# Attention by head pairs: four probability buffers, paired value matmuls and evacuations, re-packed scratch buffers and later layer-norm row loads

A Trainium2 kernel in raw Bass, reviewed for correctness before it was run.

## The reference

~~~python
import math
import jax, jax.numpy as jnp
from jax import lax
import numpy as np
D_MODEL = 1024
BATCH = 1
SEQ = 512
DEPTH = 1
D_ATTN = 512
HEAD_DIM = 64
N_ATTN_HEADS = D_ATTN // HEAD_DIM
D_CONV = D_MODEL - D_ATTN
N_CONV_GROUPS = D_CONV // 64
CONV_WIDTH = 3
Q_BLOCK = 128
D_IN_PROJ = 3 * D_ATTN + 3 * D_CONV
N_GROUPS = 4
EXPERTS_PER_GROUP = 8
N_EXPERTS = N_GROUPS * EXPERTS_PER_GROUP
TOP_K_IN_GROUP = 2
D_EXPERT = 256
DEEPNORM_ALPHA = (2.0 * DEPTH) ** 0.25
DEEPNORM_BETA = (8.0 * DEPTH) ** -0.25
N_ADA = 6
LN_EPS = 1e-5
kernel_name = "hybrid_stickbreak_shortconv_hmoe_deepnorm_adaln"
def _layer_norm(x, g, b):
    xf = x.astype(jnp.float32)
    mu = jnp.mean(xf, axis=-1, keepdims=True)
    var = jnp.mean(jnp.square(xf - mu), axis=-1, keepdims=True)
    y = (xf - mu) * lax.rsqrt(var + LN_EPS)
    return (y * g.astype(jnp.float32) + b.astype(jnp.float32)).astype(x.dtype)
def _stick_breaking_attention(q, k, v):
    seq = q.shape[2]
    scale = HEAD_DIM ** -0.5
    outs = []
    for blk in range(seq // Q_BLOCK):
        start = blk * Q_BLOCK
        end = start + Q_BLOCK
        qb = q[:, :, start:end].astype(jnp.float32)
        kb = k[:, :, :end].astype(jnp.float32)
        vb = v[:, :, :end]
        z = jnp.einsum('bhqd,bhkd->bhqk', qb, kb) * scale
        t_pos = start + jnp.arange(Q_BLOCK)
        s_pos = jnp.arange(end)
        causal = s_pos[None, :] < t_pos[:, None]
        log_stay = jnp.where(causal, jax.nn.log_sigmoid(-z), 0.0)
        log_stay_after = lax.cumsum(log_stay, axis=3, reverse=True) - log_stay
        a = jnp.where(causal, jnp.exp(jax.nn.log_sigmoid(z) + log_stay_after), 0.0)
        outs.append(jnp.einsum('bhqk,bhkd->bhqd', a.astype(vb.dtype), vb))
    return jnp.concatenate(outs, axis=2)
def _causal_depthwise_conv(u, w):
    seq = u.shape[1]
    up = jnp.pad(u, ((0, 0), (CONV_WIDTH - 1, 0), (0, 0)))
    return sum(w[kk][None, None, :] * up[:, kk:kk + seq] for kk in range(CONV_WIDTH))
def _hierarchical_moe(h, w_rg, b_rg, w_re, b_re, w_gate, w_up, w_down):
    t = h.shape[0]
    hf = h.astype(jnp.float32)
    group_logits = hf @ w_rg.astype(jnp.float32) + b_rg.astype(jnp.float32)
    group_probs = jax.nn.softmax(group_logits, axis=-1)
    g_prob, g_idx = lax.top_k(group_probs, 1)
    exp_logits = (hf @ w_re.astype(jnp.float32) + b_re.astype(jnp.float32))
    exp_logits = exp_logits.reshape(t, N_GROUPS, EXPERTS_PER_GROUP)
    sel_logits = jnp.take_along_axis(exp_logits, g_idx[:, :, None], axis=1)[:, 0]
    sel_probs = jax.nn.softmax(sel_logits, axis=-1)
    top_p, top_i = lax.top_k(sel_probs, TOP_K_IN_GROUP)
    top_w = top_p / jnp.sum(top_p, axis=-1, keepdims=True) * g_prob
    in_group = jnp.sum(jax.nn.one_hot(top_i, EXPERTS_PER_GROUP, dtype=jnp.float32)
                       * top_w[:, :, None], axis=1)
    combine = jax.nn.one_hot(g_idx[:, 0], N_GROUPS, dtype=jnp.float32)[:, :, None] \
        * in_group[:, None, :]
    combine = combine.astype(h.dtype)
    w_gate = w_gate.reshape(N_GROUPS, EXPERTS_PER_GROUP, D_MODEL, D_EXPERT)
    w_up = w_up.reshape(N_GROUPS, EXPERTS_PER_GROUP, D_MODEL, D_EXPERT)
    w_down = w_down.reshape(N_GROUPS, EXPERTS_PER_GROUP, D_EXPERT, D_MODEL)
    y = jnp.zeros_like(h)
    for g in range(N_GROUPS):
        hid = jax.nn.silu(jnp.einsum('td,edf->tef', h, w_gate[g])) \
            * jnp.einsum('td,edf->tef', h, w_up[g])
        y = y + jnp.einsum('tef,te,efd->td', hid, combine[:, g], w_down[g])
    return y
def setup_inputs(seed: int = 0) -> dict:
    key = jax.random.key(seed)
    ks = jax.random.split(key, 20)
    f32 = jnp.float32
    d = D_MODEL
    x = jax.random.normal(ks[0], (BATCH, SEQ, d), f32)
    c = jax.random.normal(ks[1], (BATCH, d), f32)
    w_ada = jax.random.normal(ks[2], (DEPTH, d, N_ADA * d), f32) * (0.1 * d ** -0.5)
    ada_noise = 0.01 * jax.random.normal(ks[3], (DEPTH, N_ADA, d), f32)
    gate_bias = jnp.array([0.0, 0.0, 1.0, 0.0, 0.0, 1.0], f32)[None, :, None]
    b_ada = (ada_noise + gate_bias).reshape(DEPTH, N_ADA * d)
    w_in = jax.random.normal(ks[4], (DEPTH, d, D_IN_PROJ), f32) * d ** -0.5
    conv_w = jax.random.normal(ks[5], (DEPTH, CONV_WIDTH, D_CONV), f32) * CONV_WIDTH ** -0.5
    w_out = jax.random.normal(ks[6], (DEPTH, d, d), f32) * (d ** -0.5 * DEEPNORM_BETA)
    ln1_g = 1.0 + 0.01 * jax.random.normal(ks[7], (DEPTH, d), f32)
    ln1_b = 0.01 * jax.random.normal(ks[8], (DEPTH, d), f32)
    w_router_group = jax.random.normal(ks[9], (DEPTH, d, N_GROUPS), f32) * d ** -0.5
    b_router_group = 0.01 * jax.random.normal(ks[10], (DEPTH, N_GROUPS), f32)
    w_router_expert = jax.random.normal(ks[11], (DEPTH, d, N_EXPERTS), f32) * d ** -0.5
    b_router_expert = 0.01 * jax.random.normal(ks[12], (DEPTH, N_EXPERTS), f32)
    w_gate = jax.random.normal(ks[13], (DEPTH, N_EXPERTS, d, D_EXPERT), f32) * d ** -0.5
    w_up = jax.random.normal(ks[14], (DEPTH, N_EXPERTS, d, D_EXPERT), f32) * d ** -0.5
    w_down = jax.random.normal(ks[15], (DEPTH, N_EXPERTS, D_EXPERT, d), f32) \
        * (D_EXPERT ** -0.5 * DEEPNORM_BETA)
    ln2_g = 1.0 + 0.01 * jax.random.normal(ks[16], (DEPTH, d), f32)
    ln2_b = 0.01 * jax.random.normal(ks[17], (DEPTH, d), f32)
    return {"x": x, "c": c, "w_ada": w_ada, "b_ada": b_ada, "w_in": w_in,
            "conv_w": conv_w, "w_out": w_out, "ln1_g": ln1_g, "ln1_b": ln1_b,
            "w_router_group": w_router_group, "b_router_group": b_router_group,
            "w_router_expert": w_router_expert, "b_router_expert": b_router_expert,
            "w_gate": w_gate, "w_up": w_up, "w_down": w_down,
            "ln2_g": ln2_g, "ln2_b": ln2_b}
def reference(x, c, w_ada, b_ada, w_in, conv_w, w_out, ln1_g, ln1_b,
              w_router_group, b_router_group, w_router_expert, b_router_expert,
              w_gate, w_up, w_down, ln2_g, ln2_b):
    bsz, seq, d = x.shape
    for l in range(DEPTH):
        ada = (jax.nn.silu(c) @ w_ada[l] + b_ada[l]).reshape(bsz, N_ADA, d)
        shift1, scale1, gate1, shift2, scale2, gate2 = [ada[:, i][:, None, :] for i in range(N_ADA)]
        h = x * (1.0 + scale1) + shift1
        proj = h @ w_in[l]
        q, k, v, cb, cc, cx = jnp.split(
            proj, np.cumsum([D_ATTN, D_ATTN, D_ATTN, D_CONV, D_CONV]).tolist(), axis=-1)
        to_heads = lambda t: t.reshape(bsz, seq, N_ATTN_HEADS, HEAD_DIM).transpose(0, 2, 1, 3)
        attn = _stick_breaking_attention(to_heads(q), to_heads(k), to_heads(v))
        attn = attn.transpose(0, 2, 1, 3).reshape(bsz, seq, D_ATTN)
        conv = cb * _causal_depthwise_conv(cc * cx, conv_w[l])
        mix = jnp.concatenate([attn, conv], axis=-1) @ w_out[l]
        x = _layer_norm(DEEPNORM_ALPHA * x + gate1 * mix, ln1_g[l], ln1_b[l])
        h2 = (x * (1.0 + scale2) + shift2).reshape(bsz * seq, d)
        moe = _hierarchical_moe(h2, w_router_group[l], b_router_group[l],
                                w_router_expert[l], b_router_expert[l],
                                w_gate[l], w_up[l], w_down[l]).reshape(bsz, seq, d)
        x = _layer_norm(DEEPNORM_ALPHA * x + gate2 * moe, ln2_g[l], ln2_b[l])
    return x
_drawn_inputs = setup_inputs
def setup_inputs(seed=0):
    import zlib
    import numpy as np
    out = dict(_drawn_inputs(seed))
    spreads = {}
    factors = {'ln1_g': 4.21,
     'ln1_b': 4.394,
     'b_router_group': 8.0,
     'b_router_expert': 7.73,
     'ln2_g': 5.714,
     'ln2_b': 5.744}
    for name, (base, spread) in spreads.items():
        noise = np.random.default_rng([zlib.crc32(name.encode()), seed]).standard_normal(out[name].shape)
        drawn = base * np.exp(spread * noise) if base else spread * noise
        out[name] = __import__('jax').numpy.asarray(drawn.astype(out[name].dtype))
    for name, factor in factors.items():
        out[name] = (out[name] * factor).astype(out[name].dtype)
    return out
~~~

## The kernel before

This version passed the check below.

Parts that the change does not touch are left out, as marked.

~~~python
from contextlib import ExitStack
import concourse.bass as bass
from concourse import mybir
F32 = mybir.dt.float32
BF16 = mybir.dt.bfloat16
I32 = mybir.dt.int32
ALU = mybir.AluOpType
ACT = mybir.ActivationFunctionType
AX = mybir.AxisListType.X
P = 128
D = 1024
T = 512
KC = D // P
TC = T // P
DA = 512
HD = 64
NH = DA // HD
NF = DA // P
CONV_W = 3
NG, EPG = 4, 8
NE = NG * EPG
FE = 256
NADA = 6
EPS = 1e-5
ALPHA = 2.0 ** 0.25
BIG = 1e30
SLOTS = 64
HALF = NE // 2
NPAIR = NE // 2
NOVB = 16
NOVP = NOVB // 2
NCOL = NPAIR + NOVP
RING = 3
LAST0 = (NPAIR + RING - 1) // RING
SKIP = 4096
CW = 256
NSTG = 4
NADACH = NADA * D // CW
ADA1 = 2 * D // CW
ADA_PE = 5
ADA_FIRST = [0, 5, 1, 2, 6, 3, 4, 7]
Q, K_, V_, CB, CC, CX = (n * DA // CW for n in range(6))
W_ORDER = [Q, Q + 1, K_, K_ + 1, V_, V_ + 1, CC, CX, CB, CC + 1, CX + 1, CB + 1]
def stage_order():
    seq = [("ada", i) for i in ADA_FIRST]
    rest = list(range(ADA1, NADACH))
    for n, w in enumerate(W_ORDER):
        seq.append(("w", w))
        take = 2 if n < 6 else 1
        seq += [("ada", rest.pop(0)) for _ in range(min(take, len(rest)))]
    return seq
SEQ = stage_order()
CONV_OUT = [(kind, f) for g in range(2) for kind in ("cc", "cx", "cb") for f in (2 * g, 2 * g + 1)]
CONV_AT = [0, 2, 4, 5, 7, 8, 10, 11, 12]
NOWHERE = 1024
OVT = 256
DIAG, OFF0, OFF2, OFF1, ZW = 0, 512, 896, 1024, 1280
def layer_kernel(nc, x, c, w_ada, b_ada, w_in, conv_w, w_out, ln1_g, ln1_b, w_router_group,
                 b_router_group, w_router_expert, b_router_expert, w_gate, w_up, w_down,
                 ln2_g, ln2_b, out):
    ctx = ExitStack()
    with ctx:
# ... lines 63 to 65 left out
        def sem(name):
            return ctx.enter_context(nc.semaphore(name))
        KB = 1024
        EXP_B = 24 * KB
        w_gu = [[at(f"w_gu{u}{e}", [P, 2, KC, FE], (2 * u + e) * EXP_B) for e in range(2)] for u in range(RING)]
        w_dn = [[at(f"w_dn{u}{e}", [P, 2, D], (2 * u + e) * EXP_B + 16 * KB) for e in range(2)] for u in range(RING)]
        PAIR1, PAIR2, REST = 48 * KB, 96 * KB, 144 * KB
        stage = [at(f"stage{n}", [P, KC, CW], n * 8 * KB) for n in range(NSTG)]
        acc_rows = at("acc_rows", [P, 4 * D], 32 * KB)
        qz = at("qz", [P, NH, T], PAIR1)
        kT = at("kT", [P, NF, T], PAIR1 + 16 * KB)
        v = at("v", [P, TC, DA], PAIR1 + 24 * KB)
        expo = [at(f"expo{n}", [P, ZW], o) for n, o in enumerate((PAIR1 + 32 * KB, PAIR1 + 37 * KB, REST + 48 * KB))]
        acc_cols = at("acc_cols", [P, ADA_PE * CW], PAIR1 + 32 * KB)
        conv_rows = at("conv_rows", [P, P], PAIR1 + 42 * KB)
        suffix = [at(f"suffix{n}", [P, 3 * P], PAIR1 + 42 * KB + n * 1536) for n in range(2)]
        u_conv = [at("u_conv0", [P, T], PAIR1 + 45 * KB), at("u_conv1", [P, T], PAIR2 + 46 * KB)]
        b24 = at("b24", [P, CW], PAIR1 + 47 * KB)
        wo = at("wo", [P, KC, D], PAIR2)
        softp = [at(f"softp{n}", [P, ZW], PAIR2 + 32 * KB + n * 5 * KB) for n in range(2)]
        cc_sb = [at(f"cc_sb{n}", [P, T], PAIR2 + 42 * KB + n * 2 * KB) for n in range(2)]
        h2nat = at("h2nat", [P, D], PAIR2 + 32 * KB)
        h2p = [at(f"h2p{n}", [P, D], PAIR2 + (36 + 4 * n) * KB) for n in range(2)]
        h2T = at("h2T", [P, KC, P], PAIR2 + 44 * KB)
        xs = at("xs", [P, TC, D], REST)
        hT = at("hT", [P, KC, T], REST + 16 * KB)
        rows = [at(f"rows_{n}", [P, D], REST + (16 + 4 * k) * KB) for k, n in enumerate(("gate1", "a2", "b2", "gate2"))]
        gate1r, a2r, b2r, gate2r = rows
        ysb = [at(f"ysb{n}", [P, D], REST + (16 + 4 * n) * KB) for n in range(RING)]
        mixT = at("mixT", [P, KC, T], REST + 32 * KB)
        xT = [at(f"xT{n}", [P, KC, P], REST + (32 + 4 * n) * KB) for n in range(RING)]
        xg = [at(f"xg{n}", [P, D], REST + (44 + 4 * n) * KB) for n in range(RING)]
        g1r = at("g1r", [P, D], REST + 48 * KB)
        b1r = at("b1r", [P, D], REST + 52 * KB)
        y_tok = [at(f"y_tok{i}", [P, 2, D], PAIR1 + i * 8 * KB) for i in range(TC)]
        g2r = at("g2r", [P, D], PAIR2)
        bb2r = at("bb2r", [P, D], PAIR2 + 4 * KB)
        small = [REST + 56 * KB]
        def sm(name, shape, dt=F32):
            n = 1
# ... lines 106 to 138 left out
        assert base + small[0] <= nc.sbuf_usable_end, (small[0], nc.sbuf_usable_end - base)
        hidT = [at("hidT0", [P, P], REST + 56 * KB + 512), at("hidT1", [P, P], REST + 56 * KB + 1024)]
        rt = [REST + 20 * KB]
        def rtm(name, shape, dt=F32):
            n = 1
# ... lines 144 to 146 left out
            rt[0] += n * (2 if dt == BF16 else 4)
            assert rt[0] <= REST + 28 * KB
            return at(name, shape, o, dt)
        lg = rtm("lg", [P, TC, NG + NE])
# ... lines 151 to 161 left out
        ps = ctx.enter_context(nc.psum_tensor("ps", [P, 8, 512], F32))
        flat = ps.rearrange("p b n -> p (b n)")
        h2_dram = nc.dram_tensor("h2_dram", [T, D], F32, kind="Internal").ap()
        y_dram = nc.dram_tensor("y_dram", [2 * T, D], F32, kind="Internal").ap()
# ... lines 166 to 185 left out
        sp_done, sp_masked, suf_done, tri_done = sem("sp_done"), sem("sp_masked"), sem("suf_done"), sem("tri_done")
        prob_done, prob_masked, av_done, av_ev = sem("prob_done"), sem("prob_masked"), sem("av_done"), sem("av_ev")
        row_done, row_ev, rows_ready, scaled = sem("row_done"), sem("row_ev"), sem("rows_ready"), sem("scaled")
        out_done, mixg_done, var_done, rstd_done = sem("out_done"), sem("mixg_done"), sem("var_done"), sem("rstd_done")
# ... lines 190 to 209 left out
        PROJ_USED = [2, 4, 6, 8, 12, 16]
        w_at = {("w", w): n for n, w in enumerate(W_ORDER)}
        stage_at = {what: n for n, what in enumerate(SEQ)}
        def landed(eng, what):
            n = stage_at[what]
            eng.wait_ge(ld_stage[n % NSTG], 16 * (n // NSTG + 1))
            return stage[n % NSTG]
        def released(eng, what):
            if what[0] == "ada" and ADA_PE <= what[1] < ADA1:
                eng.wait_ge(ada_pe_done, what[1] - ADA_PE + 1)
            elif what[0] == "ada":
# ... lines 221 to 223 left out
            else:
                eng.wait_ge(conv_done, 2 * (w_at[what] - 5))
        def zbank(h):
            return flat[:, (h % 2) * 1536:(h % 2) * 1536 + ZW]
        def expert_weights(which, ex):
            w = which[0, bass.ds(ex, 1)]
# ... lines 230 to 232 left out
        def _(sp):
            for n, (kind, i) in enumerate(SEQ):
                if n >= NSTG:
                    released(sp, SEQ[n - NSTG])
                src = w_ada[0].rearrange("(p k) n -> p k n", k=KC) if kind == "ada" else \
                    w_in[0].rearrange("(k p) n -> p k n", p=P)
                sp.dma_start(stage[n % NSTG][:], src[:, :, w_cols(i)]).then_inc(ld_stage[n % NSTG], 16)
            sp.dma_start(wo[:], w_out[0].rearrange("(k p) n -> p k n", p=P)).then_inc(ld_wo, 16)
            def load_gu(u, e, ex):
                for g, w in enumerate((w_gate, w_up)):
                    src = w[0, bass.ds(ex, 1)].rearrange("o (p k) f -> p (o k) f", k=KC)
                    sp.dma_start(w_gu[u][e][:, g], src).then_inc(ld_gu[u][e], 16)
            def load_dn(u, e, ex):
                src = w_down[0, bass.ds(ex, 1)].rearrange("o (a p) n -> p (o a) n", p=P)
                sp.dma_start(w_dn[u][e][:], src).then_inc(ld_dn[u][e], 16)
            sp.wait_ge(row_done, 8)
            for j in range(RING):
                if j == 1:
                    sp.wait_ge(av_done, NH)
                    sp.wait_ge(conv_ev, len(CONV_OUT))
                if j == 2:
                    sp.wait_ge(out_done, TC)
                for e in range(2):
                    if (j, e) == (2, 1):
                        sp.wait_ge(logit_done, TC)
                        for n in range(2):
                            sp.wait_ge(st_h2[n], 32)
                    load_gu(j, e, j + e * HALF)
                    load_dn(j, e, j + e * HALF)
            def refill(i, u, first=False):
                j3 = RING * i - RING + u
                sp.wait_ge(gu_done, 2 * j3 + 1)
                load_gu(u, 0, RING * i + u)
                if not first:
                    sp.wait_ge(dn_done, 2 * j3)
                    load_dn((u - 1) % RING, 1, RING * i + u - 1 + HALF)
# ... lines 269 to 272 left out
            for u in range(RING):
                refill(1, u, first=u == 0)
            with sp.Fori(2, NPAIR // RING) as i:
                for u in range(RING):
# ... lines 277 to 282 left out
            with sp.If(more > 0):
                with sp.Fori(0, NOVP) as j:
                    sp.wait_ge(dn_done, NE + 2 * j)
                    for e in range(2):
                        ex = sp.value_load(blk_exp[0:1, bass.ds(j + e * NOVP, 1)], min_val=0, max_val=NE - 1)
                        for g, w in enumerate((w_gate, w_up)):
                            sp.dma_start(w_gu[0][e][:, g], w[0, bass.ds(ex, 1)].rearrange("o (p k) f -> p (o k) f", k=KC)
                                         ).then_inc(ov_ld, 16)
# ... lines 291 to 293 left out
            sp.wait_ge(dn_done, NE - 3)
            sp.dma_start(g2r[:], ln2_g[0].partition_broadcast(P)).then_inc(ld_g2, 16)
            sp.dma_start(bb2r[:], ln2_b[0].partition_broadcast(P)).then_inc(ld_g2, 16)
            for u in range(RING):
                sp.wait_ge(scattered[u], 16 * (NPAIR // RING + (u == 0)))
# ... lines 299 to 306 left out
        def _(pool):
# ... lines 308 to 313 left out
            g.memset(mh[:], -0.5).then_inc(fills, 1)
            g.iota(iota[:], [[1, P]], base=0, channel_multiplier=0, allow_small_or_imprecise_dtypes=True)
            g.iota(lowv[:], [[1, 2], [0, TC]], base=0, channel_multiplier=2, allow_small_or_imprecise_dtypes=True)
            g.iota(highv[:], [[0, 2], [2 * P, TC]], base=0, channel_multiplier=0, allow_small_or_imprecise_dtypes=True)
            pool.wait_ge(fills, 6)
            g.affine_select(out=ident[:], in_=ident[:], compare_op=ALU.not_equal, fill=1.0, base=0,
                            pattern=[[-1, P]], channel_multiplier=1).then_inc(consts, 1)
            g.affine_select(out=tri_neg[:], in_=neg_ones[:], compare_op=ALU.is_ge, fill=0.0, base=0,
                            pattern=[[-1, P]], channel_multiplier=1)
            g.affine_select(out=before[:], in_=ones_b[:], compare_op=ALU.is_gt, fill=0.0, base=0,
                            pattern=[[1, P]], channel_multiplier=-1)
            g.memset(qz[:], 0.0).then_inc(consts, 1)
            def mask(t):
                d = t[:, DIAG:DIAG + T].rearrange("p (j t) -> p j t", t=P)
                return g.affine_select(out=d, in_=d, compare_op=ALU.is_gt, fill=0.0, base=0,
                                       pattern=[[0, TC], [1, P]], channel_multiplier=-1)
            def mask_probs(h):
                pool.wait_ge(prob_done, h + 1)
                mask(expo[h % 3]).then_inc(prob_masked, 1)
            for h in range(NH):
                pool.wait_ge(sp_done, h + 1)
                mask(softp[h % 2]).then_inc(sp_masked, 1)
                if h > 0:
                    mask_probs(h - 1)
            mask_probs(NH - 1)
            pool.wait_ge(rows_ready, 1)
            g.tensor_scalar(g1r[:], g1r[:], ALPHA, None, ALU.mult).then_inc(scaled, 1)
            g.tensor_scalar(b1r[:], b1r[:], ALPHA, None, ALU.mult).then_inc(scaled, 1)
            def inv_std(n):
                pool.wait_ge(var_done, n + 1)
                g.tensor_tensor(rstd[:, n:n + 1], var_e[:, n:n + 1], mh[:], ALU.pow).then_inc(rstd_done, 1)
            def x1_rows(i):
                pool.wait_ge(scaled, 2)
                pool.wait_ge(normed, i + 1)
                g.tensor_tensor(xs[:, i], xs[:, i], g1r[:], ALU.mult).then_inc(pool_did, 1)
                pool.wait_ge(pool_did, i + 1)
                g.tensor_tensor(xs[:, i], xs[:, i], b1r[:], ALU.add).then_inc(x1_done, 1)
            def gather(j, buf, sem_done):
                g.indirect_dma_start(out=buf[:], out_offset=None, in_=h2_dram,
                                     in_offset=bass.IndirectOffsetOnAxis(ap=slot_tok[:, j:j + 1], axis=0),
                                     bounds_check=T - 1, oob_is_err=False).then_inc(sem_done, 16)
            def scatter(j, buf, sem_done):
                g.indirect_dma_start(out=y_dram, out_offset=bass.IndirectOffsetOnAxis(ap=slot_row[:, j:j + 1], axis=0),
                                     in_=buf[:], in_offset=None,
                                     bounds_check=2 * T - 1, oob_is_err=False).then_inc(sem_done, 16)
            for i in range(TC):
                inv_std(i)
# ... lines 361 to 398 left out
        def _(act):
# ... lines 400 to 406 left out
            act.wait_ge(ld_c, 16)
            s.activation(csil[:, 1], csil[:, 0], ACT.Exp, scale=-1.0).then_inc(exp_c, 1)
            act.dma_start(w_r[:, :, 0:NG], w_router_group[0].rearrange("(p k) g -> p k g", k=KC)).then_inc(ld_wr, 16)
            act.dma_start(w_r[:, :, NG:], w_router_expert[0].rearrange("(p k) g -> p k g", k=KC)).then_inc(ld_wr, 16)
            act.dma_start(b_r[:, 0:NG], b_router_group[0].partition_broadcast(P)).then_inc(ld_br, 16)
            act.dma_start(b_r[:, NG:], b_router_expert[0].partition_broadcast(P)).then_inc(ld_br, 16)
            for k in range(KC):
                act.wait_ge(xt_done, k + 1)
                s.copy(hT[:, k], ps[:, k % 4, :]).then_inc(xt_ev, 1)
            act.wait_ge(consts, 2)
            for n in range(16):
                act.wait_ge(proj_done, n + 1)
                src = ps[:, n % 4]
                if n < 4:
                    s.mul(qz[0:HD, 2 * n], src[0:HD], HD ** -0.5)
                    s.mul(qz[HD:P, 2 * n + 1], src[HD:P], HD ** -0.5).then_inc(proj_ev, 1)
                elif n < 8:
                    s.copy(kT[:, n - 4], src).then_inc(proj_ev, 1)
                else:
                    half, i = divmod(n - 8, TC)
                    s.copy(v[:, i, w_cols(half)], src[:, 0:CW]).then_inc(proj_ev, 1)
            def softplus_tail(h):
                e = expo[h % 3]
                act.wait_ge(z_done, h + 1)
                if h >= 3:
                    act.wait_ge(av_done, h - 2)
                s.activation(e[:], zbank(h), ACT.Abs).then_inc(abs_done, 1)
                act.wait_ge(abs_done, h + 1)
                s.activation(e[:], e[:], ACT.Exp, scale=-1.0).then_inc(exp_done, 1)
                act.wait_ge(exp_done, h + 1)
                s.activation(e[:], e[:], ACT.Ln, bias=1.0).then_inc(ln_done, 1)
            def av_out(h):
                b = (h % 2) * HD
                act.wait_ge(av_done, h + 1)
                s.copy(mixT[b:b + HD, h // 2], ps[b:b + HD, 7]).then_inc(av_ev, 1)
            softplus_tail(0)
            for h in range(NH):
                for n in range(CONV_AT[h], CONV_AT[h + 1]):
                    kind, f = CONV_OUT[n]
                    if kind == "cc":
                        act.wait_ge(conv_done, n + 1)
                        if f >= 2:
                            act.wait_ge(conv_ev, conv_before("cb", f - 2))
                        s.copy(cc_sb[f % 2][:], ps[:, 6]).then_inc(conv_ev, 1)
                if h + 1 < NH:
                    softplus_tail(h + 1)
                if h > 0:
                    av_out(h - 1)
                if h == NH - 2:
                    act.dma_start(g1r[:], ln1_g[0].partition_broadcast(P)).then_inc(ld_g1, 16)
                    act.dma_start(b1r[:], ln1_b[0].partition_broadcast(P)).then_inc(ld_b1, 16)
                act.wait_ge(tri_done, h + 1)
                act.wait_ge(sp_done, h + 1)
                s.activation(expo[h % 3][:], zbank(h), ACT.Exp).then_inc(prob_done, 1)
            av_out(NH - 1)
            act.wait_ge(conv_done, len(CONV_OUT))
            for r in range(8):
                act.wait_ge(row_done, r + 1)
                dst = (gate1r, b2r, a2r, gate2r)[r // 2]
                s.copy(dst[:, (r % 2) * 512:(r % 2 + 1) * 512], ps[:, r % 4]).then_inc(row_ev, 1)
            for i in range(TC):
                act.wait_ge(h2_done, i + 1)
                act.dma_start(h2_dram.rearrange("(i p) n -> i p n", p=P)[i], h2p[i % 2][:]).then_inc(st_h2[i % 2], 16)
                act.wait_ge(h2t_done, i + 1)
                if i > 0:
                    act.wait_ge(logit_done, i)
                s.copy(h2T.rearrange("p k t -> p (k t)"), flat[:, 0:D]).then_inc(h2t_ev, 1)
                act.wait_ge(shift_done, i + 1)
                s.activation(xs[:, i], xs[:, i], ACT.Identity, scale=rstd[:, i:i + 1], bias=shift_n[:, i:i + 1]
                             ).then_inc(normed, 1)
            act.wait_ge(gsub_done, 1)
            s.activation(g4[:, 1], g4[:, 0], ACT.Exp).then_inc(gexp_done, 1)
            act.wait_ge(esub_done, 1)
            s.activation(sc[:, 2, 0], sc[:, 1, 0], ACT.Exp).then_inc(eexp_done, 1)
            def xe_copy(j, u):
                act.wait_ge(xe_done, j + 1)
                if not isinstance(j, int) or j >= RING:
                    act.wait_ge(gu_done, 2 * j - 2 * RING + 2)
                s.copy(xT[u].rearrange("p k t -> p (k t)"), flat[:, 0:D]).then_inc(xe_ev, 1)
            def hid_t(y, e):
                act.wait_ge(tr_done, y + 1)
                if not isinstance(y, int) or y >= 2:
                    act.wait_ge(dn_done, y - 1)
                s.copy(hidT[e][:], ps[:, 4 + e, 0:P]).then_inc(tr_ev, 1)
            def silu(y, e):
                act.wait_ge(gu_done, y + 1)
                if not isinstance(y, int) or y >= 2:
                    act.wait_ge(hid_done, y - 1)
                s.activation(silu_sb[e][:], ps[:, 2 + e, 0:P], ACT.Silu).then_inc(silu_done, 1)
            def pair(i, u, first=False, last=False):
                j = RING * i + u
                if not first:
                    hid_t(2 * j - 1, 1)
                silu(2 * j, 0)
# ... lines 501 to 505 left out
            for u in range(RING):
                pair(0, u, first=u == 0)
            with act.Fori(1, NPAIR // RING) as i:
                for u in range(RING):
                    pair(i, u)
            pair(NPAIR // RING, 0, last=True)
            hid_t(NE - 1, 1)
            act.wait_ge(flag_ready, 1)
            more = act.value_load(flag[0:1, 0:1], min_val=0, max_val=NOVB)
            with act.If(more > 0):
                with act.Fori(0, NOVP) as j:
                    act.wait_ge(xe_done, NPAIR + j + 1)
                    s.copy(xT[0].rearrange("p k t -> p (k t)"), flat[:, 0:D]).then_inc(xe_ev, 1)
                    for e in range(2):
                        act.wait_ge(gu_done, NE + 2 * j + e + 1)
                        s.activation(silu_sb[e][:], ps[:, 2 + e, 0:P], ACT.Silu).then_inc(silu_done, 1)
                        act.wait_ge(tr_done, NE + 2 * j + e + 1)
                        s.copy(hidT[e][:], ps[:, 4 + e, 0:P]).then_inc(tr_ev, 1)
            for i in range(TC - 1):
                act.wait_ge(centred, i + 1)
# ... lines 526 to 528 left out
        def _(dve):
# ... lines 530 to 560 left out
            link(w.tensor_copy(colsb[:, 0:KC], ps[:, 7, 0:KC]))
            link(w.tensor_scalar(colsb[:, KC:], ps[:, 7, KC:2 * KC], 1.0, None, ALU.add))
            for k in range(KC):
                dve.wait_ge(xt_ev, k + 1)
                w.tensor_scalar(hT[:, k], hT[:, k], colsb[:, KC + k:KC + k + 1], colsb[:, k:k + 1],
                                ALU.mult, ALU.add).then_inc(ht_done, 1)
            for i in range(ADA1, 20):
                ada(i)
            def softplus(h):
                dve.wait_ge(ln_done, h + 1)
                if h >= 2:
                    dve.wait_ge(tri_done, h - 1)
                w.scalar_tensor_tensor(out=softp[h % 2][:], in0=zbank(h), scalar=0.0, in1=expo[h % 3][:],
                                       op0=ALU.max, op1=ALU.add).then_inc(sp_done, 1)
            def suffix_sums(h):
                f, sx = softp[h % 2], suffix[h % 2]
                dve.wait_ge(sp_masked, h + 1)
                did(w.tensor_tensor(sx[:, 0:P], f[:, DIAG + 3 * P:DIAG + 4 * P], f[:, OFF2:OFF2 + P], ALU.add))
                did(w.tensor_tensor(sx[:, P:2 * P], f[:, DIAG + 2 * P:DIAG + 3 * P], f[:, OFF1:OFF1 + P], ALU.add))
                settle()
                w.tensor_tensor(sx[:, 2 * P:3 * P], f[:, OFF1 + P:OFF1 + 2 * P], sx[:, 0:P], ALU.add).then_inc(suf_done, 1)
            def conv(n):
                kind, f = CONV_OUT[n]
                y, u = cc_sb[f % 2], u_conv[f % 2]
                if kind == "cc":
                    return
                dve.wait_ge(conv_done, n + 1)
                dve.wait_ge(conv_ev, n)
                if kind == "cx":
                    w.tensor_tensor(u[:], ps[:, 6], y[:], ALU.mult).then_inc(conv_ev, 1)
                    dve.wait_ge(conv_ev, n + 1)
                    link(w.tensor_scalar(y[:], u[:], cwT[:, 2 * NF + f:2 * NF + f + 1], None, ALU.mult))
                    link(w.scalar_tensor_tensor(out=y[:, 1:], in0=u[:, :T - 1], scalar=cwT[:, NF + f:NF + f + 1],
                                                in1=y[:, 1:], op0=ALU.mult, op1=ALU.add))
                    did(w.scalar_tensor_tensor(out=y[:, 2:], in0=u[:, :T - 2], scalar=cwT[:, f:f + 1],
                                               in1=y[:, 2:], op0=ALU.mult, op1=ALU.add))
                else:
                    settle()
                    w.tensor_tensor(mixT[:, NF + f], ps[:, 6], y[:], ALU.mult).then_inc(conv_ev, 1)
            dve.wait_ge(cw_ev, 1)
            for h in range(NH):
                softplus(h)
                suffix_sums(h)
# ... lines 604 to 607 left out
            dve.wait_ge(row_ev, 6)
            dve.wait_ge(ld_g1, 16)
            dve.wait_ge(ld_b1, 16)
            dve.wait_ge(tri_done, NH)
            link(w.tensor_scalar(a2r[:], a2r[:], 1.0, None, ALU.add))
            link(w.tensor_tensor(h2nat[:], a2r[:], b1r[:], ALU.mult))
            did(w.tensor_tensor(b2r[:], b2r[:], h2nat[:], ALU.add))
            link(w.tensor_tensor(a2r[:], a2r[:], g1r[:], ALU.mult))
            w.engine_nop().then_inc(rows_ready, 1)
            def stats(i, n):
# ... lines 618 to 677 left out
            MO = T // SLOTS - 1
# ... lines 679 to 687 left out
            def row_hot(row):
                return w.tensor_tensor(rowhot[:], kc8(row).unsqueeze(2).to_broadcast([P, 8, P]),
                                       iota[:].unsqueeze(1).to_broadcast([P, 8, P]), ALU.is_equal)
            def slots_of(tab, first, n):
                ta, tb = lem.rearrange("p c e -> p (c e)")[:, 0:n], lem.rearrange("p c e -> p (c e)")[:, n:2 * n]
                link(w.tensor_scalar(ta, tab[:, 2], -1.0, -float(SKIP), ALU.add, ALU.mult))
# ... lines 694 to 764 left out
            def y_out(y, e, u, i=0):
# ... lines 766 to 772 left out
                ins.then_inc(y_ev, 1)
            def pair(i, u, first=False):
                j = RING * i + u
                hidden(2 * j, 0)
# ... lines 777 to 819 left out
        def _(pe):
# ... lines 821 to 825 left out
            def ada_cols(i):
                st = landed(pe, ("ada", i))
                for f in range(CW // P):
                    col = ps[:, 7, i * (CW // P) + f:i * (CW // P) + f + 1]
                    for k in range(KC):
                        t.matmul(col, st[:, k, f * P:(f + 1) * P], csil[:, 3, k:k + 1], start=k == 0, stop=False)
                    ins = t.matmul(col, b24[:, f * P:(f + 1) * P], ident[:, i:i + 1], start=False, stop=True)
                ins.then_inc(ada_pe_done, 1)
            pe.wait_ge(cs_ready, 1)
# ... lines 835 to 847 left out
            for k in range(ADA_PE * CW // P):
                pe.wait_ge(ada_done, k * P // CW + 1)
                ins = t.matmul(ps[:, 7, k:k + 1], acc_cols[:, k * P:(k + 1) * P], ones[:, 0:1], start=True, stop=True)
            ins.then_inc(cols_done, 1)
            pe.wait_ge(xt_ev, KC)
# ... lines 853 to 875 left out
            def scores(h):
                z, f = zbank(h), h // 2
                if h >= 2:
                    pe.wait_ge(prob_done, h - 1)
                key = lambda j: kT[:, f, j * P:(j + 1) * P]
                for j in range(TC):
                    t.matmul(z[:, DIAG + j * P:DIAG + (j + 1) * P], key(j), qz[:, h, j * P:(j + 1) * P],
                             start=j == 0, stop=False, skip_group_check=True)
                t.matmul(z[:, OFF0:OFF0 + 3 * P], key(0), qz[:, h, P:T], start=True, stop=False, skip_group_check=True)
                t.matmul(z[:, OFF2:OFF2 + P], key(2), qz[:, h, 3 * P:T], start=False, stop=False, skip_group_check=True)
                t.matmul(z[:, OFF1:OFF1 + 2 * P], key(1), qz[:, h, 2 * P:T], start=True, stop=False,
                         skip_group_check=True).then_inc(z_done, 1)
            def conv_proj(n):
                kind, f = CONV_OUT[n]
                wi = {"cc": CC, "cx": CX, "cb": CB}[kind] + f // 2
                st = landed(pe, ("w", wi))
                if n > 0:
                    pe.wait_ge(conv_ev, n)
                for k in range(KC):
                    ins = t.matmul(ps[:, 6], st[:, k, (f % 2) * P:(f % 2 + 1) * P], hT[:, k], start=k == 0, stop=k == KC - 1)
                ins.then_inc(conv_done, 1)
            def attend(h):
                b = (h % 2) * HD
                a, o = expo[h % 3], ps[b:b + HD, 7]
                val = lambda j: v[:, j, h * HD:(h + 1) * HD]
                pe.wait_ge(prob_masked, h + 1)
                if h >= 2:
                    pe.wait_ge(av_ev, h - 1)
                for j in range(TC):
                    t.matmul(o[:, j * P:(j + 1) * P], val(j), a[:, DIAG + j * P:DIAG + (j + 1) * P],
                             start=j == 0, stop=False, skip_group_check=True)
                t.matmul(o[:, P:T], val(0), a[:, OFF0:OFF0 + 3 * P], start=False, stop=False, skip_group_check=True)
                t.matmul(o[:, 2 * P:T], val(1), a[:, OFF1:OFF1 + 2 * P], start=False, stop=False, skip_group_check=True)
                t.matmul(o[:, 3 * P:T], val(2), a[:, OFF2:OFF2 + P], start=False, stop=True,
                         skip_group_check=True).then_inc(av_done, 1)
            def later_keys(h):
                z, f, sx = zbank(h), softp[h % 2], suffix[h % 2]
                pe.wait_ge(suf_done, h + 1)
                add = lambda to, m, r, stop=False: t.matmul(to, m, r, start=False, stop=stop, skip_group_check=True)
                add(z[:, 0:512], tri_neg[:], f[:, 0:512], True)
                add(z[:, 512:1024], tri_neg[:], f[:, 512:1024])
                add(z[:, 1024:ZW], tri_neg[:], f[:, 1024:ZW])
                add(z[:, OFF0:OFF0 + P], neg_ones[:], f[:, DIAG + P:DIAG + 2 * P])
                add(z[:, OFF0 + P:OFF0 + 3 * P], neg_ones[:], sx[:, P:3 * P])
                add(z[:, OFF2:OFF2 + P], neg_ones[:], f[:, DIAG + 3 * P:DIAG + 4 * P], True)
                add(z[:, OFF1:OFF1 + P], neg_ones[:], f[:, DIAG + 2 * P:DIAG + 3 * P])
                add(z[:, OFF1 + P:OFF1 + 2 * P], neg_ones[:], sx[:, 0:P], True).then_inc(tri_done, 1)
            pe.wait_ge(proj_ev, 16)
            pe.wait_ge(cw_ev, 1)
            scores(0)
            for h in range(NH):
                if h + 1 < NH:
                    scores(h + 1)
                for n in range(CONV_AT[h], CONV_AT[h + 1]):
                    conv_proj(n)
                if h > 0:
                    attend(h - 1)
                later_keys(h)
            attend(NH - 1)
            pe.wait_ge(ada_done, NADACH - (ADA1 - ADA_PE))
            pe.wait_ge(prob_done, NH)
            for r in range(8):
                if r >= 4:
                    pe.wait_ge(row_ev, r - 3)
                t.matmul(ps[:, r % 4], ones[:], acc_rows[:, r * 512:(r + 1) * 512], start=True, stop=True).then_inc(row_done, 1)
            def project_out(i):
                if i == 1:
                    pe.wait_ge(av_ev, NH)
                    pe.wait_ge(conv_ev, len(CONV_OUT))
                if i >= 2:
                    pe.wait_ge(mixg_done, i - 1)
                for n in range(2):
                    for k in range(KC):
                        ins = t.matmul(ps[:, 4 + 2 * (i % 2) + n], mixT[:, k, i * P:(i + 1) * P],
                                       wo[:, k, n * 512:(n + 1) * 512], start=k == 0, stop=k == KC - 1)
                ins.then_inc(out_done, 1)
            def transpose_h2(i):
                pe.wait_ge(h2_done, i + 1)
                pe.wait_ge(row_ev, 8)
                if i > 0:
                    pe.wait_ge(h2t_ev, i)
                for k in range(KC):
                    ins = t.transpose(flat[:, k * P:(k + 1) * P], h2p[i % 2][:, k * P:(k + 1) * P], ident[:])
                ins.then_inc(h2t_done, 1)
            def route(i):
                pe.wait_ge(h2t_ev, i + 1)
                for k in range(KC):
                    ins = t.matmul(ps[:, 2, i * (NG + NE):(i + 1) * (NG + NE)], h2T[:, k], w_r[:, k],
                                   start=k == 0, stop=k == KC - 1)
                ins.then_inc(logit_done, 1)
            pe.wait_ge(ld_wo, 16)
            pe.wait_ge(ld_wr, 32)
            pe.wait_ge(av_ev, NH)
            pe.wait_ge(conv_ev, len(CONV_OUT))
            project_out(0)
            project_out(1)
            transpose_h2(0)
            project_out(2)
            route(0)
            transpose_h2(1)
            project_out(3)
            route(1)
            for i in (2, 3):
                transpose_h2(i)
                route(i)
            pe.wait_ge(mb_done, 1)
            pe.wait_ge(mixg_done, TC)
            m2d = mb.rearrange("p c e -> p (c e)")
            t.matmul(ps[:, 5, 0:P], before[:], m2d, start=True, stop=False, skip_group_check=True)
            for c in range(1, TC):
                t.matmul(ps[:, 5, c * NE:P], ones_b[:], m2d[:, 0:(TC - c) * NE], start=False, stop=False, skip_group_check=True)
            for c in range(TC):
                ins = t.matmul(ps[:, 5, P:P + NE], ones_b[:], mb[:, c], start=False, stop=c == TC - 1, skip_group_check=True)
            ins.then_inc(pos_done, 1)
            def slot_table(n, to, cols):
                pe.wait_ge(hot_done, n)
                for c in range(8):
                    ins = t.matmul(to, rowhot[:, c], cols[:, c].rearrange("p s n -> p (s n)"), start=c == 0, stop=c == 7)
                ins.then_inc(tab_done, 1)
            slot_table(1, ps[:, 4, 0:3 * NPAIR], colhot)
# ... lines 996 to 1017 left out
            def finish(y, e, u, i):
# ... lines 1019 to 1022 left out
                down(e, u, dn_done)
            def pair(i, u, first=False, last=False):
                j = RING * i + u
                pu, pi = ((u - 1) % RING, i - 1 if u == 0 else i)
                if not first:
                    turn(2 * j - 1, 1)
                pe.wait_ge(xe_ev, j + 1)
                pe.wait_ge(ld_gu[u][0], 32 * (i + 1))
                if not first:
                    pe.wait_ge(hid_done, 2 * j - 1)
                gate_up(0, u, u, gu_done)
# ... lines 1034 to 1073 left out
_INS = ["x", "c", "w_ada", "b_ada", "w_in", "conv_w", "w_out", "ln1_g", "ln1_b", "w_router_group",
        "b_router_group", "w_router_expert", "b_router_expert", "w_gate", "w_up", "w_down", "ln2_g", "ln2_b"]
_OUTS = [((1, T, D), "float32")]
def kernel(**inputs):
# ... lines 1078 to 1083 left out
    for name in _INS:
        a = _np.ascontiguousarray(inputs[name])
        arrays[f"in_{name}_dram"] = a
        args.append(nc.dram_tensor(f"in_{name}_dram", a.shape, _mybir.dt.from_np(a.dtype), kind="ExternalInput").ap())
    for i, (shape, dtype) in enumerate(_OUTS):
        dt = _mybir.dt.from_np(_np.dtype(dtype))
        args.append(nc.dram_tensor(f"out_{i}_dram", shape, dt, kind="ExternalOutput").ap())
# ... lines 1091 to 1094 left out
~~~

## The change

The value product of the stick-breaking attention now runs for two heads at a time, alternating between the lower and upper 64 PSUM partitions of bank 7. Neighbouring matmuls then use different column tiles, and one 128-partition copy evacuates the pair. Both heads' probabilities must live until then, so `expo` grows to four buffers. `suffix` moves to the end of REST, the two `u_conv` buffers become one, and the `g1r`/`b1r` loads move behind the last evacuation. Every `av_done` and `av_ev` count is halved to match.

~~~diff
--- before.py
+++ after.py
@@ -74,13 +74,14 @@
         acc_rows = at("acc_rows", [P, 4 * D], 32 * KB)
         qz = at("qz", [P, NH, T], PAIR1)
         kT = at("kT", [P, NF, T], PAIR1 + 16 * KB)
         v = at("v", [P, TC, DA], PAIR1 + 24 * KB)
-        expo = [at(f"expo{n}", [P, ZW], o) for n, o in enumerate((PAIR1 + 32 * KB, PAIR1 + 37 * KB, REST + 48 * KB))]
+        expo = [at(f"expo{n}", [P, ZW], o) for n, o in enumerate(
+            (PAIR1 + 32 * KB, PAIR1 + 37 * KB, REST + 48 * KB, PAIR1 + 42 * KB))]
         acc_cols = at("acc_cols", [P, ADA_PE * CW], PAIR1 + 32 * KB)
         conv_rows = at("conv_rows", [P, P], PAIR1 + 42 * KB)
-        suffix = [at(f"suffix{n}", [P, 3 * P], PAIR1 + 42 * KB + n * 1536) for n in range(2)]
-        u_conv = [at("u_conv0", [P, T], PAIR1 + 45 * KB), at("u_conv1", [P, T], PAIR2 + 46 * KB)]
+        suffix = [at(f"suffix{n}", [P, 3 * P], REST + 53 * KB + n * 1536) for n in range(2)]
+        u_conv = at("u_conv", [P, T], PAIR2 + 46 * KB)
         b24 = at("b24", [P, CW], PAIR1 + 47 * KB)
         wo = at("wo", [P, KC, D], PAIR2)
         softp = [at(f"softp{n}", [P, ZW], PAIR2 + 32 * KB + n * 5 * KB) for n in range(2)]
         cc_sb = [at(f"cc_sb{n}", [P, T], PAIR2 + 42 * KB + n * 2 * KB) for n in range(2)]
@@ -247,9 +248,9 @@
                 sp.dma_start(w_dn[u][e][:], src).then_inc(ld_dn[u][e], 16)
             sp.wait_ge(row_done, 8)
             for j in range(RING):
                 if j == 1:
-                    sp.wait_ge(av_done, NH)
+                    sp.wait_ge(av_done, NH // 2)
                     sp.wait_ge(conv_ev, len(CONV_OUT))
                 if j == 2:
                     sp.wait_ge(out_done, TC)
                 for e in range(2):
@@ -328,9 +329,9 @@
                 return g.affine_select(out=d, in_=d, compare_op=ALU.is_gt, fill=0.0, base=0,
                                        pattern=[[0, TC], [1, P]], channel_multiplier=-1)
             def mask_probs(h):
                 pool.wait_ge(prob_done, h + 1)
-                mask(expo[h % 3]).then_inc(prob_masked, 1)
+                mask(expo[h % 4]).then_inc(prob_masked, 1)
             for h in range(NH):
                 pool.wait_ge(sp_done, h + 1)
                 mask(softp[h % 2]).then_inc(sp_masked, 1)
                 if h > 0:
@@ -425,21 +426,20 @@
                 else:
                     half, i = divmod(n - 8, TC)
                     s.copy(v[:, i, w_cols(half)], src[:, 0:CW]).then_inc(proj_ev, 1)
             def softplus_tail(h):
-                e = expo[h % 3]
+                e = expo[h % 4]
                 act.wait_ge(z_done, h + 1)
-                if h >= 3:
-                    act.wait_ge(av_done, h - 2)
+                if h >= 4:
+                    act.wait_ge(av_done, (h - 4) // 2 + 1)
                 s.activation(e[:], zbank(h), ACT.Abs).then_inc(abs_done, 1)
                 act.wait_ge(abs_done, h + 1)
                 s.activation(e[:], e[:], ACT.Exp, scale=-1.0).then_inc(exp_done, 1)
                 act.wait_ge(exp_done, h + 1)
                 s.activation(e[:], e[:], ACT.Ln, bias=1.0).then_inc(ln_done, 1)
-            def av_out(h):
-                b = (h % 2) * HD
-                act.wait_ge(av_done, h + 1)
-                s.copy(mixT[b:b + HD, h // 2], ps[b:b + HD, 7]).then_inc(av_ev, 1)
+            def av_out(p):
+                act.wait_ge(av_done, p + 1)
+                s.copy(mixT[:, p], ps[:, 7]).then_inc(av_ev, 1)
             softplus_tail(0)
             for h in range(NH):
                 for n in range(CONV_AT[h], CONV_AT[h + 1]):
                     kind, f = CONV_OUT[n]
@@ -449,17 +449,16 @@
                             act.wait_ge(conv_ev, conv_before("cb", f - 2))
                         s.copy(cc_sb[f % 2][:], ps[:, 6]).then_inc(conv_ev, 1)
                 if h + 1 < NH:
                     softplus_tail(h + 1)
-                if h > 0:
-                    av_out(h - 1)
-                if h == NH - 2:
-                    act.dma_start(g1r[:], ln1_g[0].partition_broadcast(P)).then_inc(ld_g1, 16)
-                    act.dma_start(b1r[:], ln1_b[0].partition_broadcast(P)).then_inc(ld_b1, 16)
+                if h > 0 and h % 2 == 0:
+                    av_out(h // 2 - 1)
                 act.wait_ge(tri_done, h + 1)
                 act.wait_ge(sp_done, h + 1)
-                s.activation(expo[h % 3][:], zbank(h), ACT.Exp).then_inc(prob_done, 1)
-            av_out(NH - 1)
+                s.activation(expo[h % 4][:], zbank(h), ACT.Exp).then_inc(prob_done, 1)
+            av_out(NH // 2 - 1)
+            act.dma_start(g1r[:], ln1_g[0].partition_broadcast(P)).then_inc(ld_g1, 16)
+            act.dma_start(b1r[:], ln1_b[0].partition_broadcast(P)).then_inc(ld_b1, 16)
             act.wait_ge(conv_done, len(CONV_OUT))
             for r in range(8):
                 act.wait_ge(row_done, r + 1)
                 dst = (gate1r, b2r, a2r, gate2r)[r // 2]
@@ -569,9 +568,9 @@
             def softplus(h):
                 dve.wait_ge(ln_done, h + 1)
                 if h >= 2:
                     dve.wait_ge(tri_done, h - 1)
-                w.scalar_tensor_tensor(out=softp[h % 2][:], in0=zbank(h), scalar=0.0, in1=expo[h % 3][:],
+                w.scalar_tensor_tensor(out=softp[h % 2][:], in0=zbank(h), scalar=0.0, in1=expo[h % 4][:],
                                        op0=ALU.max, op1=ALU.add).then_inc(sp_done, 1)
             def suffix_sums(h):
                 f, sx = softp[h % 2], suffix[h % 2]
                 dve.wait_ge(sp_masked, h + 1)
@@ -580,9 +579,9 @@
                 settle()
                 w.tensor_tensor(sx[:, 2 * P:3 * P], f[:, OFF1 + P:OFF1 + 2 * P], sx[:, 0:P], ALU.add).then_inc(suf_done, 1)
             def conv(n):
                 kind, f = CONV_OUT[n]
-                y, u = cc_sb[f % 2], u_conv[f % 2]
+                y, u = cc_sb[f % 2], u_conv
                 if kind == "cc":
                     return
                 dve.wait_ge(conv_done, n + 1)
                 dve.wait_ge(conv_ev, n)
@@ -893,22 +892,21 @@
                     pe.wait_ge(conv_ev, n)
                 for k in range(KC):
                     ins = t.matmul(ps[:, 6], st[:, k, (f % 2) * P:(f % 2 + 1) * P], hT[:, k], start=k == 0, stop=k == KC - 1)
                 ins.then_inc(conv_done, 1)
-            def attend(h):
-                b = (h % 2) * HD
-                a, o = expo[h % 3], ps[b:b + HD, 7]
-                val = lambda j: v[:, j, h * HD:(h + 1) * HD]
-                pe.wait_ge(prob_masked, h + 1)
-                if h >= 2:
-                    pe.wait_ge(av_ev, h - 1)
-                for j in range(TC):
-                    t.matmul(o[:, j * P:(j + 1) * P], val(j), a[:, DIAG + j * P:DIAG + (j + 1) * P],
-                             start=j == 0, stop=False, skip_group_check=True)
-                t.matmul(o[:, P:T], val(0), a[:, OFF0:OFF0 + 3 * P], start=False, stop=False, skip_group_check=True)
-                t.matmul(o[:, 2 * P:T], val(1), a[:, OFF1:OFF1 + 2 * P], start=False, stop=False, skip_group_check=True)
-                t.matmul(o[:, 3 * P:T], val(2), a[:, OFF2:OFF2 + P], start=False, stop=True,
-                         skip_group_check=True).then_inc(av_done, 1)
+            def attend(p):
+                pe.wait_ge(prob_masked, 2 * p + 2)
+                if p > 0:
+                    pe.wait_ge(av_ev, p)
+                parts = [(slice(j * P, (j + 1) * P), j, DIAG + j * P, P) for j in range(TC)]
+                parts += [(slice(P, T), 0, OFF0, 3 * P), (slice(2 * P, T), 1, OFF1, 2 * P), (slice(3 * P, T), 2, OFF2, P)]
+                for n, (cols, j, first, width) in enumerate(parts):
+                    for h in (2 * p, 2 * p + 1):
+                        b = (h % 2) * HD
+                        ins = t.matmul(ps[b:b + HD, 7, cols], v[:, j, h * HD:(h + 1) * HD],
+                                       expo[h % 4][:, first:first + width], start=n == 0,
+                                       stop=n == len(parts) - 1, skip_group_check=True)
+                ins.then_inc(av_done, 1)
             def later_keys(h):
                 z, f, sx = zbank(h), softp[h % 2], suffix[h % 2]
                 pe.wait_ge(suf_done, h + 1)
                 add = lambda to, m, r, stop=False: t.matmul(to, m, r, start=False, stop=stop, skip_group_check=True)
@@ -927,21 +925,21 @@
                 if h + 1 < NH:
                     scores(h + 1)
                 for n in range(CONV_AT[h], CONV_AT[h + 1]):
                     conv_proj(n)
-                if h > 0:
-                    attend(h - 1)
+                if h > 0 and h % 2 == 0:
+                    attend(h // 2 - 1)
                 later_keys(h)
-            attend(NH - 1)
+            attend(NH // 2 - 1)
             pe.wait_ge(ada_done, NADACH - (ADA1 - ADA_PE))
             pe.wait_ge(prob_done, NH)
             for r in range(8):
                 if r >= 4:
                     pe.wait_ge(row_ev, r - 3)
                 t.matmul(ps[:, r % 4], ones[:], acc_rows[:, r * 512:(r + 1) * 512], start=True, stop=True).then_inc(row_done, 1)
             def project_out(i):
                 if i == 1:
-                    pe.wait_ge(av_ev, NH)
+                    pe.wait_ge(av_ev, NH // 2)
                     pe.wait_ge(conv_ev, len(CONV_OUT))
                 if i >= 2:
                     pe.wait_ge(mixg_done, i - 1)
                 for n in range(2):
@@ -964,9 +962,9 @@
                                    start=k == 0, stop=k == KC - 1)
                 ins.then_inc(logit_done, 1)
             pe.wait_ge(ld_wo, 16)
             pe.wait_ge(ld_wr, 32)
-            pe.wait_ge(av_ev, NH)
+            pe.wait_ge(av_ev, NH // 2)
             pe.wait_ge(conv_ev, len(CONV_OUT))
             project_out(0)
             project_out(1)
             transpose_h2(0)
~~~

## The check

The check is the build for the chip, then a run in the instruction-level simulator with its race detector on. The run must end, and the outputs must be finite and agree with the reference within bounds. The ways it can end:

A. it passes
B. a data race: two accesses to the same memory (SBUF, PSUM or DRAM) that nothing orders, a PSUM bank conflict among them
C. a semaphore race: a wait that different increments can meet, or an increment or clear that is not ordered with a wait and can change what the wait sees
D. deadlock or hang: instructions wait on each other for ever, whether the build finds the cycle, the simulator stops, or the run times out
E. NaN or inf turns up in an output or on the way
F. wrong values: finite, but they differ from the reference by more than the check allows
G. a read of memory that was never written or still holds another tile's data, or an access out of bounds
H. the build refuses the kernel: no space, an operand or instruction that the hardware rules do not allow, or a check of the builder such as low-precision accumulation
I. the chip stops the program with an error

## The review, before the run

**Layout.**
- `expo` is 1280 × 4 = 5 KB. `expo3` covers PAIR1+42..47 KB and ends where `b24` starts.
- `suffix` covers REST+53..56 KB. `expo2` ends at 53 KB and `small` starts at 56 KB.
- `expo3` overlays `conv_rows`. PE waits `cw_ev` before `scores(0)`, and ACT first writes `expo3` after `z_done` 4, so the order holds.
- `b1r` (REST+52..56 KB) now overlays `suffix` and the end of `expo2`. Its DMA is issued after `av_out(NH // 2 - 1)`. By then ACT has waited `tri_done` 8 and `av_done` 4, which covers the `later_keys` reads, the DVE and Pool accesses and the last `attend`.
- SP overwrites PAIR1 after `av_done` 4 and `row_done` 8. No attention buffer there is still in use.

**`expo` reuse.** `softplus_tail(h)` waits `av_done >= (h - 4) // 2 + 1`. Heads 4 and 5 wait for 1 (pair 0), and heads 6 and 7 wait for 2 (pair 1). These are exactly the pairs that last read the same slot. ACT, Pool, DVE and PE all index `h % 4`.

**Counts.** `av_done` and `av_ev` each reach 4. The visible waits ask for `p + 1`, `p`, at most 2, or `NH // 2`. No visible wait on either semaphore still asks for 8.

**Deadlock.**
- `attend(0)` runs in PE trip 2 and needs `prob_masked` 2. Pool reaches that after `sp_done` 3, which needs `ln_done` 3 and `tri_done` 1. Neither depends on `later_keys(2)`.
- `attend(1)` in trip 4 needs `sp_done` 5, hence ACT's tail for head 4, hence `z_done` 5 and `av_done` 1. Both come earlier in PE order.
- `attend(2)` needs head 6's tail, hence `z_done` 7 and `av_done` 2. Both are earlier.
- `attend(3)` follows `later_keys(7)`, and Pool ends with `mask_probs(7)`. No cycle was found.

**PSUM bank 7.** The even head writes quadrants 0–1 and the odd head quadrants 2–3. The Trainium skill's PSUM page says `first_mm` clears only the written quadrants, so the two open groups are independent. Even a clear across all partitions would be harmless, because columns 0:P receive no later accumulation. Each remaining column block is first written after both starts, and the off-diagonal parts then add. The last matmul of the odd head signals `av_done`. `attend(p)` waits `av_ev >= p`, so ACT's read of the bank never meets the next pair. `mixT[:, p]` receives the same rows as the two half copies did.

**Least trusted place: the single `u_conv`.**
- `CONV_OUT` puts cx0 and cx1 at n = 2 and 3, both in DVE trip 1. It puts cx2 and cx3 at n = 8 and 9, both in trip 5.
- The last operation of cx0 reads `u[:, :T - 2]` under `did(...)`, with no visible settle after it. cx1 then writes `u[:]`.
- Its waits, `conv_done` 4 and `conv_ev` 3, follow only from cx0's first write of `u`, not from that last read. Two buffers kept these apart before.
- What remains is a write-after-read between two instructions of one engine. The skill's TensorE page calls the VectorE queue strict FIFO. The stale results measured on the VectorE page are read-after-write.
- An element of `u` should therefore be read before the next instruction overwrites it, and values should be right. The exposure is a detector that demands a semaphore for this hazard too. No visible line of the old kernel settles whether it does.
- The two writes of `u` are ordered by `conv_ev` 3. `h2T` reuses those bytes only after cb's `settle()` and the full `conv_ev` count.

**Numerics.** Products and accumulation order within a head are unchanged. No newly uninitialised read was found, and slices and dtypes match the old ones.

The counts, layout and bank sharing close. The same-engine overwrite of `u` is the one open point, and in-order execution makes it more likely harmless than reported.

A 0.57, B 0.33, C 0.01, D 0.02, E 0.01, F 0.02, G 0.02, H 0.01, I 0.01

Forecast: A

## The result

The version failed with a data race.

~~~text
RaceCondition: Single-core race (core 0)
WRITE(u_conv_77) without proper synchronization with prior op READ(u_conv_77) which is DVE instruction #188, but this WRITE is only synchronized with DVE instructions through #187.
Prior Instruction I-1596 : DVE TensorScalarPtr wait:S[dve_did]>=154 out=[dt.float32@cc_sb0_82_set+2:[[512, 128], [1, 510]]] in=[dt.float32@u_conv_77_set:[[512, 128], [1, 510]], dt.float32@cwT_130_set:[[12, 128], [1, 1]], dt.float32@cc_sb0_82_set+2:[[512, 128], [1, 510]]] op0=AluOpType.mult reverse0=False op1=AluOpType.add reverse1=False apply_transpose=False is_tensor_scalar_addr=False is_scalar_tensor_tensor=True is_tensor_tensor_scan=False negate_second_output=False  update:S[dve_did]++1
Current Instruction I-1599 : DVE TensorTensor wait:S[conv_ev]>=3 out=[dt.float32@u_conv_77_set:[[512, 128], [1, 512]]] in=[dt.float32@ps_set+3072:[[4096, 128], [1, 512]], dt.float32@cc_sb1_83_set:[[512, 128], [1, 512]]] op=AluOpType.mult  update:S[conv_ev]++1
  Fil
~~~

## The repair

A later version passed the same check. Against the failing version:

~~~diff
--- before.py
+++ after.py
@@ -579,28 +579,28 @@
                 settle()
                 w.tensor_tensor(sx[:, 2 * P:3 * P], f[:, OFF1 + P:OFF1 + 2 * P], sx[:, 0:P], ALU.add).then_inc(suf_done, 1)
             def conv(n):
                 kind, f = CONV_OUT[n]
                 y, u = cc_sb[f % 2], u_conv
                 if kind == "cc":
                     return
                 dve.wait_ge(conv_done, n + 1)
                 dve.wait_ge(conv_ev, n)
+                settle()
                 if kind == "cx":
                     w.tensor_tensor(u[:], ps[:, 6], y[:], ALU.mult).then_inc(conv_ev, 1)
                     dve.wait_ge(conv_ev, n + 1)
                     link(w.tensor_scalar(y[:], u[:], cwT[:, 2 * NF + f:2 * NF + f + 1], None, ALU.mult))
                     link(w.scalar_tensor_tensor(out=y[:, 1:], in0=u[:, :T - 1], scalar=cwT[:, NF + f:NF + f + 1],
                                                 in1=y[:, 1:], op0=ALU.mult, op1=ALU.add))
                     did(w.scalar_tensor_tensor(out=y[:, 2:], in0=u[:, :T - 2], scalar=cwT[:, f:f + 1],
                                                in1=y[:, 2:], op0=ALU.mult, op1=ALU.add))
                 else:
-                    settle()
                     w.tensor_tensor(mixT[:, NF + f], ps[:, 6], y[:], ALU.mult).then_inc(conv_ev, 1)
             dve.wait_ge(cw_ev, 1)
             for h in range(NH):
                 softplus(h)
                 suffix_sums(h)
                 for n in range(CONV_AT[h], CONV_AT[h + 1]):
                     conv(n)
                 if 20 + h < NADACH:
                     ada(20 + h)
~~~

## Which parts matter

Each of these was run through the same check:

- only the part of the repair at lines 588 to 588 (from `if kind == "cx":`) of the failing version: passed the check
- only the part of the repair at lines 597 to 597 (from `settle()`) of the failing version: failed with a data race, as before

## Why

**The fault.** The change replaces the two convolution buffers by one: `u_conv = at("u_conv", [P, T], PAIR2 + 46 * KB)`, used through `y, u = cc_sb[f % 2], u_conv`. `conv` was left with waits that suited two buffers.

**Which instructions.** `CONV_OUT` begins cc0, cc1, cx0, cx1, cb0, cb1, so n = 2 is cx for f = 0 and n = 3 is cx for f = 1. `CONV_AT` starts 0, 2, 4, so both fall in DVE trip h = 1.
- The current instruction waits `S[conv_ev]>=3`, reads `cc_sb1` and reads PSUM at element 3072, which is 6 × 512, or bank 6. It is cx1's `w.tensor_tensor(u[:], ps[:, 6], y[:], ALU.mult)`.
- The prior instruction updates `cc_sb0` from element 2 and reads 510 elements of `u`. It is cx0's last tap, which reads `u[:, :T - 2]`.

**Why nothing orders them.**
1. ACT's two cc copies raise `conv_ev` to 2. cx0's write of `u` raises it to 3, and that write comes before cx0's three taps.
2. The last tap stands under `did(...)`. The message shows that it updates `dve_did` and not `conv_ev`.
3. cx1 waits `conv_ev` 3, which step 1 already met. It also waits `conv_done` 4; PE's `conv_proj(3)` waits for the same weight stage as `conv_proj(2)` and for `conv_ev` 3, so that proves nothing more.
4. No wait on `dve_did` follows the last tap before cx1 overwrites `u`.

The tool therefore finds the read at DVE #188 and ordering only through #187. The last tap carries `wait:S[dve_did]>=154`, which fits earlier DVE work being ordered while the tap itself is not.

In the old version cx1 wrote `u_conv1`, and `u_conv0` was next written at n = 8. That came after cb0's `settle()` at n = 4. In the new version cx2 and cx3 (n = 8 and 9, trip 5) repeat the unordered pattern. The printed message shows only the first pair.

**The repair.** It puts `settle()` after the two waits and before `if kind == "cx":`, so every cx and cb first waits for DVE's outstanding `did` work. Alone, this insertion passed the check. The bodies of `link`, `did` and `settle` are not shown; that `settle()` waits on `dve_did` is inferred from their use and from the message. On that reading the repair cures the race, because the overwrite now waits for the reader's completion.

Removing the old `settle()` from the cb branch is only tidying. Alone it failed as before, since cx still had no such wait. With the new `settle()` in place, cb has already settled by that point and the old call is redundant.

The four `expo` buffers, paired `attend`, halved counts, moved `suffix` and later row loads are not part of the fault: they stand unchanged in the version that passed. Going back to two `u_conv` buffers should also remove the race, but `expo3` now covers the old place of `u_conv0`, so new space would be needed (not run).

**Not settled.** The failing run does not show whether the values would have been right without the wait.

## On a chip

Harm on the chip is doubtful but not ruled out. The Trainium skill's PSUM page calls the VectorE queue strict FIFO, and the stale results measured on its VectorE page are reads after writes, whereas this is a write after a read. Nothing shown measures that case on silicon, so what is established is the checker's objection.

## The review in hindsight

The review found the exact pair, cx0's read of `u[:, :T - 2]` under `did(...)` and cx1's write of `u[:]`. It also saw that `conv_done` 4 and `conv_ev` 3 do not cover that read. It then chose A with B at 0.33.

The step that went wrong is the close: "in-order execution makes it more likely harmless than reported". That uses how the engine would probably behave to decide a question about the race detector. The check asks whether something orders two accesses to the same memory, and the review had just shown that no visible wait does. That the detector accepts queue order as ordering for a same-engine overwrite was treated as the likelier case, although the review itself said that no visible line settles it.

The code leaned the other way. The taps in `conv` go through `link` and `did`, and cb calls `settle`. Where cx overwrites `y` after reading it, `dve.wait_ge(conv_ev, n + 1)` stands between. That wait also serves the read of `u`, so it is not proof, but it gave no example of an overwrite left to program order. The review itself noted "Two buffers kept these apart before", and the change removed that separation without adding a wait.

The layout, `av_done`/`av_ev` counts, deadlock trace and bank 7 analysis agree with the later pass, which kept all of those lines.

## What to carry to other kernels

When two alternating buffers become one, list each buffer's last reader and next writer again, even when both run on the same engine. Then check that the semaphore the writer waits on is raised by that last reader, or by something ordered after its completion, and not by an earlier instruction of the same step. In this run the race detector did not take DVE program order as ordering for an overwrite after a read, so in explicitly synchronised code look for a wait that covers the reader's completion.
